# A change to a kernel

A Trainium2 kernel in raw Bass. Each change is traced through the code before it is run; then its result is given, and at the end why.

## The inputs

From the reference program:

~~~python
D_MODEL = 2048
BATCH = 1
SEQ = 256
DEPTH = 2
DEC_BATCH = 8
DEC_SEQ = 4
PAST_LEN = 2048
PAGE_SIZE = 128
N_META = 16
POOL_WINDOWS = (2, 4, 8, 16)
N_POOL_GROUPS = len(POOL_WINDOWS)
POOL_GROUP = D_MODEL // N_POOL_GROUPS
POOL_STATE = max(POOL_WINDOWS) - 1
HEAD_SIZE = 64
N_HEADS = D_MODEL // HEAD_SIZE
DECAY_LORA = max(32, int(round(1.8 * D_MODEL ** 0.5 / 32)) * 32)
AAA_LORA = max(32, int(round(1.8 * D_MODEL ** 0.5 / 32)) * 32)
MV_LORA = max(32, int(round(1.3 * D_MODEL ** 0.5 / 32)) * 32)
GATE_LORA = max(32, int(round(0.6 * D_MODEL ** 0.8 / 32)) * 32)
D_FF = ((8 * D_MODEL // 3 + 127) // 128) * 128
CONV_WIDTH = 3
N_POOL_LAYERS = (DEPTH + 1) // 2
N_RWKV_LAYERS = DEPTH // 2
NORM_EPS = 1e-6
GN_EPS = 64e-5
kernel_name = "poolformer_rwkv7_convffn_hybrid_step"
~~~

The reference program's inputs, by name, type and shape:

~~~text
x_prompt: float32 [1, 256, 2048]
x_sample: float32 [8, 4, 2048]
state_pool: float32 [1, 8, 15, 2048]
state_rwkv_shift: float32 [1, 8, 2048]
state_rwkv_wkv: float32 [1, 8, 32, 64, 64]
state_ffn_conv: float32 [2, 8, 2, 11008]
meta_tokens: float32 [16, 2048]
norm_mix: float32 [2, 2048]
norm_ffn: float32 [2, 2048]
norm_out: float32 [2048]
pool_w: float32 [1, 4, 512, 512]
pool_scale: float32 [1, 2048]
rwkv_mu: float32 [1, 6, 2048]
rwkv_wr: float32 [1, 2048, 2048]
rwkv_wk: float32 [1, 2048, 2048]
rwkv_wv: float32 [1, 2048, 2048]
rwkv_wo: float32 [1, 2048, 2048]
rwkv_w0: float32 [1, 2048]
rwkv_w1: float32 [1, 2048, 96]
rwkv_w2: float32 [1, 96, 2048]
rwkv_a0: float32 [1, 2048]
rwkv_a1: float32 [1, 2048, 96]
rwkv_a2: float32 [1, 96, 2048]
rwkv_v0: float32 [0, 2048]
rwkv_v1: float32 [0, 2048, 64]
rwkv_v2: float32 [0, 64, 2048]
rwkv_g1: float32 [1, 2048, 256]
rwkv_g2: float32 [1, 256, 2048]
rwkv_kk: float32 [1, 2048]
rwkv_ka: float32 [1, 2048]
rwkv_rk: float32 [1, 32, 64]
rwkv_lnw: float32 [1, 2048]
rwkv_lnb: float32 [1, 2048]
ffn_w_in: float32 [2, 2048, 11008]
ffn_conv_w: float32 [2, 3, 11008]
ffn_conv_b: float32 [2, 11008]
ffn_w_out: float32 [2, 5504, 2048]
~~~

## The kernel

This version passes the check below. Parts that the changes do not touch are left out, as marked.

~~~python
import math
import numpy as np
import concourse.bass as bass
from concourse import mybir
D = 2048
N_META, SEQ = 16, 256
PROMPT = N_META + SEQ
NSEQ, TSAMPLE = 8, 4
TOK = PROMPT + NSEQ * TSAMPLE
KT = D // 128
D_FF = 5504
FT = D_FF // 128
LAYERS = 2
POOL_STATE = 15
WINDOWS = (2, 4, 8, 16)
HEADS, HS = 32, 64
PAIRS = HEADS // 2
C = 64
CHUNKS = 5
PADTOK = C * CHUNKS
TAIL = 4 * C
TAILP = PROMPT - TAIL
EXT = 2 + PROMPT + NSEQ * (2 + TSAMPLE)
CONVW = EXT - 2
# ... lines 25 to 28 left out
PEXT = POOL_STATE + PROMPT + NSEQ * (POOL_STATE + TSAMPLE)
PS0 = POOL_STATE + PROMPT
# ... lines 31 to 50 left out
FIRST, COUNT = {}, {}
_g = 0
for _n, _c, _s in PHASES:
    FIRST[_n], COUNT[_n] = _g, _c
    _g += _c
GROUPS = _g
PCOL = {n: 16 * i for i, n in enumerate(
    ["mix0", "ffn0", "mix1", "ffn1", "out", "scale", "mu0", "mu1", "mu2", "mu3", "mu4", "mu5",
# ... lines 59 to 69 stand in the diff
        at, w = CCOL[name]
        out[:, at:at + w] = np.asarray(a, np.float32).reshape(128, w)
    row = np.arange(128) % 64
    t = np.arange(64)
    put("eye", row[:, None] == t[None, :])
    seq = np.where(t < TAILP, 0, 1 + np.minimum((t - TAILP) // TSAMPLE, NSEQ - 1))
    dead = t >= TAILP + NSEQ * TSAMPLE
    for tail in (False, True):
        same = (seq[row][:, None] == seq[None, :]) & ~dead[row][:, None] & ~dead[None, :] if tail else np.ones((128, 64), bool)
        strict = same & (row[:, None] < t[None, :])
        upto = same & (row[:, None] <= t[None, :])
        put("gram_tail" if tail else "gram", np.concatenate([upto, strict], 1))
    lev = []
    for l in range(6):
        m = 1 << l
        r, c = (t[None, :], row[:, None]) if l == 0 else (row[:, None], t[None, :])
        low = (r // (2 * m) == c // (2 * m)) & (r % (2 * m) >= m) & (c % (2 * m) < m)
# ... lines 87 to 95 stand in the diff
class Steps:
    def __init__(self, eng, sem):
        self.eng, self.sem, self.base, self.off = eng, sem, 0, 0
    def done(self, ins):
        ins.then_inc(self.sem, 1)
        self.off += 1
        return ins
    def wait(self):
        self.eng.wait_ge(self.sem, self.base + self.off)
    def enter(self, i, per):
        self.start, self.per = self.base + self.off, per
# ... lines 107 to 110 left out
def build(nc, W_all, L2_all, xT, params, ffnpar, consts, pool_st, shift_st, wkv_st, conv_st,
# ... lines 112 to 114 left out
    top = [(nc.sbuf_base + 63) // 64 * 64]
    def sb(name, shape, dt=f32, at=None):
        ptr = top if at is None else at
        t = nc.alloc_sbuf_tensor_at(name, shape, dt, offset=ptr[0]).ap()
        ptr[0] += (4 * int(np.prod(shape[1:])) + 31) // 32 * 32
        assert ptr[0] <= nc.sbuf_usable_end, (name, ptr[0])
        return t
    RAW = [sb(f"raw{q}", [128, 8 * 128]) for q in range(4)]
    WHI = [sb(f"whi{q}", [128, 8 * 128], f32r) for q in range(4)]
    WLO = [sb(f"wlo{q}", [128, 8 * 128], f32r) for q in range(4)]
    at_hh = list(top)
# ... lines 126 to 136 stand in the diff
    squares, sumsq, meansq, rnorm = [sb(n, [128, TOK]) for n in ("squares", "sumsq", "meansq", "rnorm")]
    ones = sb("ones", [128, 128])
    at_mix = list(top)
    mix = [sb(f"mix{i}", [128, TOK]) for i in range(4)]
    at_x = list(top)
    at_x0 = at_x[0]
# ... lines 143 to 150 stand in the diff
    AHI = sb("act_hi", [128, 16, TOK], f32r, at=at)
    ALO = sb("act_lo", [128, 16, TOK], f32r, at=at)
    uext = [sb(f"uext{i}", [128, EXT], at=at) for i in range(2)]
    conv = [sb(f"conv{i}", [128, CONVW], at=at) for i in range(2)]
    sgate = sb("sgate", [128, CONVW], at=at)
# ... lines 156 to 159 left out
    at = list(top)
# ... lines 161 to 170 left out
    AR = [sb(f"ar{i}", [128, 2, PADTOK], at=at_hh) for i in range(2)]
    TK = [[sb(f"tok_{n}{i}", [128, CHUNKS, C], at=at_hh) for n in "bkv"] for i in range(2)]
    GR = [sb(f"gram{i}", [128, CHUNKS, 2, 2, C], at=at_hh) for i in range(2)]
    X = [sb(f"inv{i}", [128, 2, CHUNKS, C], at=at_hh) for i in range(2)]
# ... lines 175 to 180 left out
        sb(n, [128, PADTOK], at=at_x) for n in ("decay", "nkk", "pinv", "ta", "tb", "tc", "kp", "ppt")]
    SOUT = sb("sout", [128, 9, C], at=at_x)
    BR, KR, VR = [sb(n, [128, PADTOK], at=at_x) for n in ("b_rows", "k_rows", "v_rows")]
# ... lines 184 to 186 left out
    SAX, VX = sb("sax", [128, 9, C], at=at_mix), sb("vx", [128, 9, C], at=at_mix)
# ... lines 188 to 191 left out
    bank = [nc.alloc_psum_tensor(f"bank{i}", [128, 512], f32).ap() for i in range(8)]
    def con(name):
        at_, w = CCOL[name]
        return CON[:, at_:at_ + w]
    def par(name, m):
        return PAR[:, ds(PCOL[name] + m)]
    eye = con("eye")
    mm_ = nc.tensor.matmul
    def sem(name):
        return nc.alloc_semaphore(name)
    raw_loaded = [sem(f"raw_loaded{q}") for q in range(4)]
# ... lines 203 to 218 stand in the diff
    vec_step, act_step, pool_step = sem("vec_step"), sem("act_step"), sem("pool_step")
    RSEMS = """lora_mm gate_mm kksum_mm bonus_mm trans_mm gram_mm gates_ready kp_ready kksq_ready kkroot
        bd_ready ar_ready ar_used at_ready rkk_ready vr_ready bonus_ready gg_ready tok_act tok_vec pend_ready xt2_ready x2_mm
        x2_ready t1_mm t1_ready xup_mm z_mm s0_mm s0a_ready rhs_mm rhs_ready sa_mm sa_ready
        y_mm s_mm sp_ready s_ready y_ready sax_ready vx_ready fin_mm fin_ready mean_mm centered ycsq_ready gram_b_mm
        sout_ready stk_ready trans_bk_mm var_mm var_ready gnroot scaled affine out_ready wkv_stored kkmax_ready z_left ta_ready kr_ready pool_gate act_gate""".split()
    (lora_mm, gate_mm, kksum_mm, bonus_mm, trans_mm, gram_mm, gates_ready, kp_ready, kksq_ready, kkroot,
# ... lines 226 to 229 left out
     kkmax_ready, z_left, ta_ready, kr_ready, pool_gate, act_gate) = [sem(n) for n in RSEMS]
    xset_ready = [sem(f"xset_ready{z}") for z in range(2)]
    s0_loaded = [sem(f"s0_loaded{i}") for i in range(2)]
# ... lines 233 to 252 left out
    def b_read(m, tile):
        half = 3 + tile // 8
        return {"a": 4 * (G["kl"] + W_GROUP) + half, "g": 4 * (G["kl"] + A_GROUP) + half,
                "v": 4 * (G["kl"] + G_GROUP) + 4, "r": end("kl")}.get(m)
    def operand(m):
        return {"k": (HHI, HLO), "r": (HHI1, HLO1)}.get(m, (BHI, BLO))
    def shifted(tt, ts, link, k0, k1):
        k = slice(k0, k1)
# ... lines 261 to 275 stand in the diff
        return not isinstance(t, int) or t + 2 < PAIRS
    def made(n):
        return min(n, PAIRS) if isinstance(n, int) else n
# ... lines 279 to 300 left out
    G = FIRST
    def end(name):
        return 4 * (FIRST[name] + COUNT[name])
    def prompt(t):
        return t[..., 0:PROMPT]
    def samples(t):
        return t[:, PROMPT:TOK].rearrange("p (b e) -> p b e", b=NSEQ)
    def ext_samples(t, n):
        return t[:, n + PROMPT:].rearrange("p (b e) -> p b e", b=NSEQ)
# ... lines 310 to 319 left out
    with nc.Block() as block:
        @block.sync
        def _(sp):
            def load_group(G_, name, behind=wlo_ready):
                sizes = SIZES[name]
                for q in range(4):
                    if behind is not None:
                        sp.wait_ge(behind, 4 * G_ + (q - 3))
                    sp.dma_start(RAW[q][:, 0:sizes[q] * 128], W_all[4 * G_ + q, :, 0:sizes[q] * 128])\
                        .then_inc(raw_loaded[q], 16)
            def load_rest(name, first=1):
                with sp.Fori(0, COUNT[name] - first) as g:
                    load_group(G[name] + first + g, name)
# ... lines 333 to 349 stand in the diff
                    sp.wait_ge(pool_stored, 16)
                    sp.wait_ge(unit_used, end("pool"))
                else:
                    sp.wait_ge(x_done, X_BEFORE[3])
                    sp.wait_ge(wkv_stored, 16 * PAIRS)
                load_mlp(layer)
                load_rest(first)
# ... lines 357 to 362 left out
            sp.wait_ge(ulast_saved, 2 * FT + 1)
# ... lines 364 to 377 left out
            for i in range(2):
                sp.dma_start(S0[i], wkv_st[i].rearrange("p (b n) -> p b n", b=NSEQ)).then_inc(s0_loaded[i], 16)
            sp.wait_ge(gg_ready, 1)
            sp.dma_start(L2[0], L2_all[2]).then_inc(l2_loaded[0], 16)
            def pair_io(p, i, weights=True, states=True):
# ... lines 383 to 387 left out
                if states:
                    sp.dma_start(S0[1 - i], wkv_st[p + 1].rearrange("p (b n) -> p b n", b=NSEQ)).then_inc(s0_loaded[1 - i], 16)
# ... lines 390 to 408 left out
        def _(pe):
# ... lines 410 to 413 left out
            def accumulate(G_, ab, name, hi, lo, free=True, rows=None):
                sizes = SIZES[name][2 * ab:2 * ab + 2]
                for i in range(2):
# ... lines 417 to 420 left out
                    for j in range(sizes[i]):
# ... lines 422 to 425 left out
                        mm = three(bank[ab][:, 0:hi.shape[2]], WHI[q][:, w], WLO[q][:, w], hi[:, k, :], lo[:, k, :],
                                   k == 0, k == sum(sizes) - 1)
                    mm.then_inc(unit_used, 1)
            def both(G_, hi, lo, rows):
                pe.wait_ge(wlo_ready, 4 * G_ + 3)
                if G_ > 2:
                    pe.wait_ge(a_free, G_ - 2)
                    pe.wait_ge(b_free, G_ - 2)
                for k in range(KT):
                    if k == 8:
                        pe.wait_ge(wlo_ready, 4 * G_ + 4)
                    pe.wait_ge(rows[0], rows[1] + k + 1)
                    for ab in range(2):
                        q, w = 2 * ab + k // 8, slice(128 * (k % 8), 128 * (k % 8) + 128)
                        mm = three(bank[ab][:, 0:hi.shape[2]], WHI[q][:, w], WLO[q][:, w], hi[:, k, :], lo[:, k, :],
                                   k == 0, k == KT - 1)
                        if k == 7 and ab == 0:
                            mm.then_inc(unit_used, 1)
                        if k == KT - 1:
                            mm.then_inc(unit_used, 1 + ab)
            def run(name, hi, lo, rows=None, start=0):
# ... lines 447 to 449 left out
                elif rows is not None:
# ... lines 451 to 453 left out
                    accumulate(G[name], 1, name, hi, lo)
                    start = 1
                with pe.Fori(0, COUNT[name] - start) as g:
                    for ab in range(2):
                        accumulate(G[name] + start + g, ab, name, hi, lo)
            def norm_sum(i):
                pe.wait_ge(sq_done, KT * i)
                live = slice(NORM0[i], TOK)
                mm_(bank[7][:, live], ones, sumsq[:, live], start=True, stop=True).then_inc(sums_done, 1)
            pe.wait_ge(ones_set, 1)
# ... lines 464 to 474 stand in the diff
                    for i in range(2):
                        for c in range(4):
                            w = slice(128 * (4 * i + c), 128 * (4 * i + c) + 128)
# ... lines 478 to 484 stand in the diff
                for s in range(3):
                    run(f"in{layer}{s}", *((HHI1, HLO1) if layer else (HHI, HLO)),
                        (h_ready, H_BEFORE[f"ffn{layer}"]) if s == 0 else None)
                    run(f"out{layer}{s}", *((AHI1, ALO1) if layer else (AHI, ALO)), (act_ready, FT * layer + SEG0[s]))
            mlp(0)
            norm_sum(2)
            for g in range(COUNT["kl"]):
                if g in (0, G_GROUP):
                    m = KL[2 * g][0]
                    both(G["kl"] + g, *operand(m), (h_ready, H_BEFORE[MIXES[m]]))
# ... lines 495 to 502 left out
            def heads(out, weights, moving, start=True, stop=True):
                for a in range(2):
                    r = slice(HS * a, HS * a + HS)
                    mm = mm_(out(r), weights(r), moving(r), start=start, stop=stop, skip_group_check=True)
# ... lines 507 to 509 left out
            def turned(dst, src):
                for c in range(CHUNKS):
                    mm = heads(lambda r: dst[r, C * c:C * c + C], lambda r: src[r, C * c:C * c + C], lambda r: eye[r, :])
                return mm
            def iteration(t, par, operands=True, inverse=True, chain=True, finish=True):
                n, m, j = t + 1, 1 - par, t - 1
                def t1_products(l, z):
# ... lines 517 to 524 left out
                    for i, c in enumerate(level_chunks(l, z)):
                        mm = heads(lambda r: bank[2 + z][r, C * i:C * i + C], lambda r: GR[par][r, c, 0, 1, :],
                                   lambda r: X[par][r, 0, c, :])
                    mm.then_inc(t1_mm, 1)
                def update_products(l, z):
# ... lines 530 to 535 left out
                    for i, c in enumerate(cs):
# ... lines 537 to 539 left out
                        mm = heads(lambda r: bank[4 + z][r, at:at + C], lambda r: T1[r, c, :], lambda r: X[par][r, 1, c, :])
                    mm.then_inc(xup_mm, 1)
                def stored_states():
                    pe.wait_ge(s0_loaded[m], by_parity(j, m))
                    pe.wait_ge(tok_vec, made(t + 1))
                    for b in range(NSEQ):
                        a, z = TAILP + TSAMPLE * b, TAILP + TSAMPLE * (b + 1)
                        mm = heads(lambda r: bank[0][r, TAIL:TAIL + 2 * C].rearrange("p (w t) -> p w t", w=2)[:, :, a:z],
# ... lines 548 to 551 left out
                def rows_of_state(c):
# ... lines 553 to 562 left out
                    if c < CHUNKS - 1:
                        mm = heads(lambda r: bank[1][r, 0:C], lambda r: AR[m][r, 1, C * c:C * c + C], lambda r: SS[r, :], start=False)
                    else:
                        heads(lambda r: bank[1][r, 0:C], lambda r: AT[m][r, :], lambda r: SS[r, :], start=False, stop=False)
                        mm = heads(lambda r: bank[1][r, 0:C], lambda r: S0A[r, :], lambda r: eye[r, :], start=False)
                    mm.then_inc(rhs_mm, 1)
                def early_products(c):
# ... lines 570 to 576 left out
                    if c:
                        w = C if c < CHUNKS - 1 else TAILP
                        mm = heads(lambda r: y(r, w), lambda r: SS[r, :], lambda r: AR[m][r, 0, C * c:C * c + w], start=False)
# ... lines 580 to 584 left out
                def late_products(c):
# ... lines 586 to 588 left out
                    mm = heads(lambda r: bank[0][r, C * c:C * c + C], lambda r: SA[r, :], lambda r: GR[m][r, c, 0, 0, :], start=False)
# ... lines 590 to 622 left out
                if operands:
                    pe.wait_ge(ar_ready, n + 1)
                    gram = lambda dst, at, rows, c: heads(lambda r: dst[r, at:at + 2 * C], lambda r: rows[r, C * c:C * c + C],
# ... lines 626 to 633 left out
                    for c in range(4):
                        mm = gram(bank[4], 2 * C * c, KR, c)
                    mm.then_inc(gram_mm, 1)
# ... lines 637 to 654 left out
                if chain:
# ... lines 656 to 659 left out
                    for lo, hi, dst in ((1, 9, bank[1][:, 0:NSEQ * C]), (0, 1, bank[3][:, 4 * C:5 * C])):
                        heads(lambda r: dst[r], lambda r: TK[m][0][r, CHUNKS - 1, :], lambda r: SAX[r, lo:hi, :], stop=False)
                        mm = heads(lambda r: dst[r], lambda r: TK[m][1][r, CHUNKS - 1, :], lambda r: VX[r, lo:hi, :], start=False)
                    mm.then_inc(fin_mm, 1)
                    pe.wait_ge(ycsq_ready, j + 1)
                    head_sums(bank[7], SQ).then_inc(var_mm, 1)
                if operands:
                    pe.wait_ge(bonus_ready, n + 1)
                    turned(bank[5], BR)
                    turned(bank[6], KR).then_inc(trans_bk_mm, 1)
# ... lines 670 to 675 stand in the diff
            for t in range(FIRST_STAGE, PAIRS + 2):
                iteration(t, t % 2, operands=-1 <= t < PAIRS - 1, inverse=0 <= t < PAIRS, chain=1 <= t <= PAIRS, finish=t >= 2)
            run("o", HHI1, HLO1, (h_ready, H_BEFORE["o"]))
            mlp(1)
            norm_sum(4)
        @block.scalar
        def _(act):
            steps = Steps(act, act_step)
# ... lines 684 to 691 stand in the diff
                act.wait_ge(ms_done, i + 1)
                activation(rnorm[:, live], meansq[:, live], ACT.Sqrt).then_inc(root_done, 1)
            def split_rows(key, src, free, between=None):
                hi, row = (HHI1, ROW0) if key in ("mu0", "o") else (HHI, 0)
# ... lines 696 to 698 left out
                act.wait_ge(unit_used, free)
                def four_tiles(k):
                    for i in range(4):
                        if n0 is not None:
                            act.wait_ge(mix_ready, n0 + 4 * k + (i + 1))
                        activation(hi[:, 4 * k + i, :], src(4 * k + i, i)[:, row:], ACT.Copy).then_inc(hhi_ready, 1)
# ... lines 705 to 710 left out
            def residual_rows(layer, lo, hi):
                for k in range(lo, hi):
                    act.wait_ge(x_done, X_BEFORE[1 + 2 * layer] - KT + k + 1)
                    act.wait_ge(unit_used, end("o") - (1 if k < 8 else 0) if layer else 2 * (k // 4) + 2)
                    activation((HHI, HHI1)[layer][:, k, :], x[:, k, ROW0 if layer else 0:], ACT.Copy,
                               scale=par(f"ffn{layer}", k)).then_inc(hhi_ready, 1)
            def two_rows(m, p):
# ... lines 718 to 720 left out
                if p % 4 == 0 and m != "w":
                    act.wait_ge(unit_used, b_read(m, 2 * p))
                for k in (2 * p, 2 * p + 1):
                    act.wait_ge(mix_ready, n0 + k + 1)
                    activation(hi[:, k, :], mix[k % 4][:, row:], ACT.Copy).then_inc(hhi_ready, 1)
# ... lines 726 to 739 left out
            def evac(name, G_, i, g):
# ... lines 741 to 744 left out
                elif name in "rv":
# ... lines 746 to 748 left out
                    dst = {"r": r_all, "v": v_all}[name]
                    row = first_row(name)
                    activation(dst[:, 2 * g + i, row:], bank[i][:, 0:TOK - row], ACT.Copy).then_inc((a_free, b_free)[i], 1)
                elif name == "kl":
                    act.wait_ge(unit_used, 4 * G_ + 2 * i + 2)
                    m, col = KL[2 * g + i]
                    free, src = (a_free, b_free)[i], bank[i][:, 0:TOK]
# ... lines 756 to 763 left out
            def iteration(t, par_, operands=True, inverse=True, chain=True, finish=True):
# ... lines 765 to 772 left out
                for s_ in range(LV):
# ... lines 774 to 810 left out
                    if chain and s_ == CHUNKS - 1:
                        act.wait_ge(*((at_ready, t + 1) if inverse else (out_ready, t - 2)))
                        act.wait_ge(y_mm, j + 1)
                        activation(YY[m], bank[0][:, 0:TOK], ACT.Copy).then_inc(y_ready, 1)
                if ahead(t):
                    if operands:
                        act.wait_ge(bonus_mm, n + 1)
                    act.sem_inc(act_gate, 1)
                    activation(TB[:, 0:TOK], k_all[:, n + 1, :], ACT.Square, scale=par("kk", n + 1)).then_inc(kksq_ready, 1)
# ... lines 820 to 829 left out
                if chain:
                    act.wait_ge(var_mm, j + 1)
                    activation(SD, bank[7][:, 0:TOK], ACT.Ln, scale=1.0 / HS, bias=GN_EPS).then_inc(var_ready, 1)
# ... lines 833 to 836 left out
                if operands:
                    act.wait_ge(trans_bk_mm, n + 1)
                    for i in range(2):
                        ins = activation(TK[m][i], bank[5 + i][:, 0:PADTOK].rearrange("p (c t) -> p c t", c=CHUNKS), ACT.Copy)
                    ins.then_inc(tok_act, 1)
                    act.wait_ge(gate_mm, n + 1)
                    act.sem_inc(act_gate, 1)
                    activation(k_all[:, n, :], bank[7][:, 0:TOK], ACT.Copy).then_inc(gg_ready, 1)
            decay_bias = 0.5 * DECAY_SCALE
            def square(k):
                activation(mix[k % 4], x[:, k, :], ACT.Square).then_inc(squared, 1)
            def square_pooled(k):
                act.wait_ge(x_done, k + 1)
# ... lines 850 to 871 stand in the diff
                    norm_root(1)
                elif name == "in10":
                    residual_rows(1, 8, KT)
# ... lines 875 to 879 left out
            for name in NAMES[1:]:
                g0, n = G[name], COUNT[name]
# ... lines 882 to 890 left out
                if name == "kl":
# ... lines 892 to 894 left out
                    activation(shlast[:, :, 1:9], h[:, :, PROMPT + TSAMPLE - 1:TOK:TSAMPLE], ACT.Copy).then_inc(shlast_ready, 1)
# ... lines 896 to 915 left out
        def _(vec):
            steps = Steps(vec, vec_step)
            tt, ts, stt = nc.vector.tensor_tensor, nc.vector.tensor_scalar, nc.vector.scalar_tensor_tensor
            def link(ins):
                steps.done(ins)
                steps.wait()
            def split(G_, name, q):
                n = SIZES[name][q] * 128
                vec.wait_ge(whi_ready, 4 * G_ + q + 1)
                tt(WLO[q][:, 0:n], RAW[q][:, 0:n], WHI[q][:, 0:n].bitcast(f32), ALU.subtract).then_inc(wlo_ready, 1)
# ... lines 926 to 960 left out
            def residual_rests(layer, lo, hi):
                n0 = H_BEFORE[f"ffn{layer}"]
                for k in range(lo, hi):
                    vec.wait_ge(hhi_ready, n0 + k + 1)
                    stt((HLO, HLO1)[layer][:, k, :], x[:, k, ROW0 if layer else 0:], par(f"ffn{layer}", k),
                        (HHI, HHI1)[layer][:, k, :].bitcast(f32), ALU.mult, ALU.subtract).then_inc(h_ready, 1)
# ... lines 967 to 1023 left out
            def iteration(t, par_, operands=True, inverse=True, chain=True, finish=True):
# ... lines 1025 to 1029 left out
                lev = lambda l, k: over(con("lev")[:, C * l:C * l + C], k)
# ... lines 1031 to 1040 left out
                def rows():
# ... lines 1042 to 1074 left out
                if operands:
# ... lines 1076 to 1079 left out
                    for z, d in zip(starts(AR[m][:, 1, :]), starts(NKK)):
                        ins = copy(z, d)
                    ins.then_inc(ar_ready, 1)
                    vec.wait_ge(kr_ready, n + 1)
                    tt(KP[:, T], KP[:, T], k_all[:, n, T], ALU.mult).then_inc(kp_ready, 1)
                    vec.wait_ge(kp_ready, n + 1)
                    tt(KR, KP, PIN, ALU.mult).then_inc(bd_ready, 1)
                    stt(TB[:, T], r_all[:, n, :], par("rk", n), KP[:, T], ALU.mult, ALU.mult).then_inc(rkk_ready, 1)
# ... lines 1088 to 1094 left out
                    tt(X[m][:, 1, :, :], left, lev(0, CHUNKS), ALU.mult).then_inc(xt2_ready, 1)
                    vec.wait_ge(gram_mm, n + 1)
                    tt(GR[m][:, 0:4, 1, :, :], four(bank[4]), pairs("gram", 4), ALU.mult).then_inc(stk_ready, 1)
                    vec.wait_ge(bonus_mm, n + 1)
                    tt(r_all[:, n, :], bank[5][:, T], v_all[:, n, T], ALU.mult).then_inc(bonus_ready, 1)
                if chain:
                    vec.wait_ge(mean_mm, j + 1)
                    stt(YY[m], bank[7][:, T], -1.0 / HS, YY[m], ALU.mult, ALU.add).then_inc(centered, 1)
                if ahead(t):
                    vec.wait_ge(kksum_mm, n + 2)
                    ts(TC[:, T], bank[3][:, T], NORM_FLOOR, None, ALU.max).then_inc(kkmax_ready, 1)
# ... lines 1106 to 1108 left out
                if chain:
                    if later(j):
                        vec.wait_ge(wkv_stored, 16 * j)
                    vec.wait_ge(fin_mm, j + 1)
                    tt(SOUT[:, 1:9, :], bank[1].rearrange("p (b v) -> p b v", b=NSEQ), S0[m], ALU.add)
                    tt(SOUT[:, 0, :], bank[3][:, 4 * C:5 * C], SS, ALU.add).then_inc(sout_ready, 1)
            for s_ in (*conv_ready, gated):
# ... lines 1116 to 1131 stand in the diff
                    m = 8 * g + 2 * q + i
                    stt(x[:, m, :], bank[2 * q + i][:, 0:TOK], par("scale", m), x[:, m, :], ALU.mult, ALU.add)\
# ... lines 1134 to 1172 stand in the diff
                if prev:
                    last = COUNT[prev] - 1
                    split(g0, name, 0)
                    up_rows(prev, g0 - 1, 0, last)
                    split(g0, name, 1)
                    evac(prev, g0 - 1, 0, last)
                    split(g0, name, 2)
                    up_rows(prev, g0 - 1, 1, last)
                    if name == "in10":
                        residual_rests(1, 0, 8)
# ... lines 1183 to 1233 left out
        def _(pool):
            steps = Steps(pool, pool_step)
            def square_sums(i):
# ... lines 1237 to 1239 left out
                with pool.Fori(0, KT) as k:
# ... lines 1241 to 1248 left out
                    pool.sem_inc(sq_done, 1)
                steps.leave(KT)
            def mlp_rows(layer):
# ... lines 1252 to 1254 left out
                if layer == 0:
                    for i in range(2):
                        ins = nc.gpsimd.memset(uext[i][:, 0:2], 0.0)
# ... lines 1258 to 1260 left out
                with pool.Fori(0, FT) as j:
                    n = FT * layer + j
                    for i in range(2):
                        col = FT * i + j
                        pool.wait_ge(conv_ready[i], n + 1)
                        nc.gpsimd.tensor_copy(u_samples(uext[i], layer)[:, :, 0:2],
                                              prefix[:, ds(col), :].rearrange("p o (b e) -> p (o b) e", b=NSEQ)).then_inc(prefix_set[i], 1)
                        pool.wait_ge(u_ready, 2 * n + i + 1)
                        nc.gpsimd.tensor_copy(ulast[:, ds(col), 0:2], uext[i][:, p:p + 2].rearrange("p (o b) -> p o b", o=1))
# ... lines 1270 to 1286 stand in the diff
                pool.wait_ge(squared, KT + k + 1)
                steps.done(nc.gpsimd.tensor_tensor(sumsq, sumsq, mix[k % 4], ALU.add))
                steps.wait()
                pool.sem_inc(sq_done, 1)
# ... lines 1291 to 1294 left out
            shifted(nc.gpsimd.tensor_tensor, nc.gpsimd.tensor_scalar, pool_link, XX_SPLIT, KT)
            pool.sem_inc(xx_ready, 1)
# ... lines 1297 to 1301 left out
            pool.wait_ge(unit_used, end("v"))
            for t in (r_all[:, :, 0:ROW0], *[b[:, TOK:] for b in (DEC, PIN, KP, VR)]):
                nc.gpsimd.memset(t, 0.0)
            pool.wait_ge(unit_used, end("r"))
            for b in (*[a[:, :, TOK:] for a in AR], *AT, S0A):
                ins = nc.gpsimd.memset(b, 0.0)
            steps.done(ins)
            steps.wait()
            pool.sem_inc(chunk_clear, 1)
            pool.wait_ge(b_free, G["o"] - 2)
# ... lines 1312 to 1350 left out
def lay_out(v):
# ... lines 1352 to 1368 left out
    for grp in range(4):
# ... lines 1370 to 1378 left out
    first = {"k": columns(f["rwkv_wk"][0]), "w": columns(widened(f["rwkv_w1"][0])),
# ... lines 1380 to 1387 left out
    rows = np.concatenate([f["meta_tokens"], f["x_prompt"][0], f["x_sample"].reshape(-1, D)], 0)
# ... lines 1389 to 1391 left out
    par = np.stack(vecs).reshape(len(vecs), KT, 128).transpose(2, 0, 1).reshape(128, NPAR)
# ... lines 1393 to 1406 left out
INPUTS = ["W_all", "L2_all", "xT", "params", "ffnpar", "consts", "pool_st", "shift_st", "wkv_st", "conv_st"]
# ... lines 1408 to 1414 left out
    ins = [nc.dram_tensor(n, arrays[n].shape, f32, kind="ExternalInput").ap() for n in INPUTS]
# ... lines 1416 to 1431 left out
~~~

## The check

Each version is built for the chip and then run in the instruction-level simulator with its race detector on. The run must end, and the outputs must be finite and agree with the reference within bounds. A version can fail by a data race, a semaphore race, a deadlock, NaN or inf, wrong values, a read of memory that it has not written, or a refusal by the build. The simulator fills memory that was never written with NaN and refuses most reads of bytes that still belong to an earlier tile.

## Change 1, to the kernel above

~~~diff
--- before.py
+++ after.py
@@ -59,11 +59,10 @@
      "w0", "a0", "kk", "ka", "lnw", "lnb", "rk"])}
 NPAR = 16 * len(PCOL)
 CCOL, _at = {}, 0
-for _n, _w in [("eye", C), ("gram", 2 * C), ("gram_tail", 2 * C), ("lev", 6 * C), ("seq", 9), ("rcnt", 4 * TOK)]:
+for _n, _w in [("eye", C), ("gram", 2 * C), ("gram_tail", 2 * C), ("lev", 6 * C), ("seq", 9), ("wcnt", 4 * 16)]:
     CCOL[_n] = (_at, _w)
     _at += _w
 NCON = _at
-NRES = CCOL["rcnt"][0]
 def constants():
     out = np.zeros((128, NCON), np.float32)
     def put(name, a):
@@ -87,9 +86,8 @@
         lev.append(low + (row[:, None] == t[None, :]))
     put("lev", np.concatenate(lev, 1))
     put("seq", (seq[row][:, None] == np.arange(9)[None, :]) & ~dead[row][:, None])
-    tok = np.arange(TOK)
-    cnt = np.stack([np.where(tok < PROMPT, np.minimum(w, tok + 1), w) for w in WINDOWS])
-    put("rcnt", np.tile((np.float32(1) / cnt.astype(np.float32)).reshape(1, -1), (128, 1)))
+    first = np.stack([np.float32(w) * (np.float32(1) / np.minimum(w, np.arange(16) + 1).astype(np.float32)) for w in WINDOWS])
+    put("wcnt", np.tile(first.reshape(1, -1), (128, 1)))
     return out
 def ds(i, n=1):
     return slice(i, i + n) if isinstance(i, int) else bass.ds(i, n)
@@ -126,11 +124,12 @@
     pdiff_all = sb("pdiff", [128, KT, TOK], at=list(top))
     HHI = sb("h_hi", [128, KT, TOK], f32r)
     at_hl = list(top)
+    xg = sb("xg", [128, KT, TOK], at=list(top))
     HLO = sb("h_lo", [128, KT, TOK], f32r)
     HHI1 = sb("h_hi1", [128, KT, ROWS1 + 2], f32r, at=list(at_hh))[:, :, 0:ROWS1]
     HLO1 = sb("h_lo1", [128, KT, ROWS1 + 2], f32r, at=at_hl)[:, :, 0:ROWS1]
     PAR = sb("par", [128, NPAR])
-    CON = sb("con", [128, NRES])
+    CON = sb("con", [128, NCON])
     w0_half, a0_half, ka_half, ka_rest, kk_neg = [
         sb(n, [128, KT]) for n in ("w0_half", "a0_half", "ka_half", "ka_rest", "kk_neg")]
     at_sq = list(top)
@@ -143,8 +142,9 @@
     x = sb("x", [128, KT, TOK])
     at = list(top)
     pext = sb("pext", [128, KT, PEXT], at=at)
-    win = [sb(f"win{i}", [128, 4, PEXT], at=at) for i in range(5)]
-    rcnt = sb("rcnt", [128, 4, TOK], at=at)
+    win = [sb(f"win{i}", [128, 4, PEXT], at=at) for i in range(2)]
+    sums = sb("sums", [128, KT, NSEQ * TSAMPLE], at=at)
+    PW = sb("pool_weights", [128, 8, 8 * 128], at=at)
     at = list(top)
     AHI1 = sb("act_hi1", [128, 16, KEPT], f32r, at=list(at))
     ALO1 = sb("act_lo1", [128, 16, KEPT], f32r, at=[at[0] + 4 * 16 * TOK])
@@ -203,16 +203,17 @@
     (whi_ready, wlo_ready, unit_used, a_free, b_free, in_loaded, pst_loaded, ffn_loaded, shift_loaded,
      pool_stored, conv0_stored, shift_stored, stored, x_done, sq_done, sums_done, ms_done, root_done,
      mix_ready, hhi_ready, h_ready, h0_ready, pdiff_ready, pool_evac,
-     pool_clear, u_ready, c0_ready, silu_ready, gated, acthi_ready, act_ready, ulast_saved,
+     pool_clear, par_loaded, xg_ready, u_ready, c0_ready, silu_ready, gated, acthi_ready, act_ready, ulast_saved,
      hid_ready, spilled, refilled, chunk_clear, out_tile, shlast_ready) = [
         sem(n) for n in """whi_ready wlo_ready unit_used a_free b_free in_loaded pst_loaded ffn_loaded
         shift_loaded pool_stored conv0_stored shift_stored stored x_done sq_done sums_done ms_done root_done
         mix_ready hhi_ready h_ready h0_ready pdiff_ready pool_evac
-        pool_clear u_ready c0_ready silu_ready gated acthi_ready act_ready ulast_saved
+        pool_clear par_loaded xg_ready u_ready c0_ready silu_ready gated acthi_ready act_ready ulast_saved
         hid_ready spilled refilled chunk_clear out_tile shlast_ready""".split()]
     ones_set, xx_ready = sem("ones_set"), sem("xx_ready")
     x_loaded = [sem(f"x_loaded{i}") for i in range(4)]
-    squared, sq_used, pooled_norm, win_ready = [sem(n) for n in ("squared", "sq_used", "pooled_norm", "win_ready")]
+    squared, sq_used, pw_loaded0 = [sem(n) for n in ("squared", "sq_used", "pw_loaded0")]
+    pw_loaded = [pw_loaded0, sem("pw_loaded1")]
     prefix_set = [sem(f"prefix_set{i}") for i in range(2)]
     conv_ready = [sem(f"conv_ready{i}") for i in range(2)]
     l2_loaded = [sem(f"l2_loaded{i}") for i in range(2)]
@@ -261,15 +262,28 @@
         tt(xx[:, k, 1:TOK], h[:, k, 0:TOK - 1], h[:, k, 1:TOK], ALU.subtract)
         link(ts(xx[:, k, 0], h[:, k, 0], -1.0, None, ALU.mult))
         link(tt(xx[:, k, PROMPT:TOK:TSAMPLE], shprev[:, k, :], h[:, k, PROMPT:TOK:TSAMPLE], ALU.subtract))
-    def windows(tt, grp, bufs, link):
+    def prompt_windows(tt, grp, link):
         src, n = pext[:, 4 * grp:4 * grp + 4, :], 0
         for s in range(grp + 1):
             d = 1 << s
-            dst = bufs[s % 2]
+            dst = win[s % 2]
             n += d
-            link(tt(dst[:, :, n:PEXT], src[:, :, n:PEXT], src[:, :, n - d:PEXT - d], ALU.add))
+            link(tt(dst[:, :, n:PS0], src[:, :, n:PS0], src[:, :, n - d:PS0 - d], ALU.add))
             src = dst
         return src
+    def by_sample(t):
+        return t.rearrange("p k (b e) -> p k b e", b=NSEQ)
+    def state_windows(tt, grp, link):
+        src, n = pext[:, 4 * grp:4 * grp + 4, :], 0
+        for s in range(grp):
+            d = 1 << s
+            dst = win[s % 2]
+            n += d
+            link(tt(dst[:, :, PS0 + n:PEXT], src[:, :, PS0 + n:PEXT], src[:, :, PS0 + n - d:PEXT - d], ALU.add))
+            src = dst
+        d, rows = 1 << grp, by_sample(src[:, :, PS0:PEXT])
+        link(tt(by_sample(sums[:, 4 * grp:4 * grp + 4, :]), rows[..., POOL_STATE:], rows[..., POOL_STATE - d:POOL_STATE + TSAMPLE - d],
+                ALU.add))
     def later(n):
         return not isinstance(n, int) or n > 0
     def ahead(t):
@@ -333,17 +347,16 @@
             def load_mlp(layer):
                 sp.dma_start(prefix, conv_st[layer]).then_inc(ffn_loaded, 16)
                 sp.dma_start(fpar, ffnpar[layer]).then_inc(ffn_loaded, 16)
+            sp.dma_start(PAR, params).then_inc(par_loaded, 16)
             for i in range(4):
                 sp.dma_start(x[:, 4 * i:4 * i + 4, :], xT[:, 4 * i:4 * i + 4, :]).then_inc(x_loaded[i], 16)
-            sp.dma_start(PAR, params).then_inc(in_loaded, 16)
-            sp.dma_start(CON, consts[:, 0:NRES]).then_inc(in_loaded, 16)
-            sp.dma_start(rcnt, consts[:, NRES:].rearrange("p (g t) -> p g t", g=4)).then_inc(pst_loaded, 16)
-            sp.dma_start(pext[:, :, POOL_STATE + PROMPT:], pool_st).then_inc(pst_loaded, 16)
-            load_group(0, "pool", None)
-            load_group(1, "pool", unit_used)
+            sp.dma_start(pext[:, :, PS0:], pool_st).then_inc(pst_loaded, 16)
+            sp.dma_start(CON, consts).then_inc(in_loaded, 16)
+            for g in range(2):
+                sp.dma_start(PW[:, 4 * g:4 * g + 4, :], W_all[4 * g:4 * g + 4].rearrange("q p n -> p q n")).then_inc(pw_loaded[g], 16)
             def mlp_loads(layer):
                 first = f"in{layer}0"
-                load_group(G[first], first, wlo_ready if layer else unit_used)
+                load_group(G[first], first, wlo_ready if layer else None)
                 if layer == 0:
                     sp.wait_ge(pdiff_ready, 4)
                     sp.dma_start(pool_out, pext[:, :, PROMPT:]).then_inc(pool_stored, 16)
@@ -464,11 +477,10 @@
             for k in range(KT):
                 pe.wait_ge(squared, k + 1)
                 mm_(bank[7][:, 0:TOK], ones, mix[k % 4], start=k == 0, stop=k == KT - 1).then_inc(sq_used, 1)
-            pe.wait_ge(in_loaded, 32)
             for g in range(2):
+                pe.wait_ge(pw_loaded[g], 16)
                 for q in range(4):
                     grp = 2 * g + q // 2
-                    pe.wait_ge(raw_loaded[q], 16 * g + 16)
                     pe.wait_ge(pdiff_ready, grp + 1)
                     if g:
                         pe.wait_ge(pool_evac, 2 * q + 2)
@@ -478,7 +490,7 @@
                             k = 4 * grp + c
                             if g == 0 and q == 3 and i == 1 and c == 0:
                                 pe.wait_ge(ms_done, 1)
-                            mm = mm_(bank[2 * q + i][:, 0:TOK], RAW[q][:, w], pdiff_all[:, k, :], start=c == 0, stop=c == 3)
+                            mm = mm_(bank[2 * q + i][:, 0:TOK], PW[:, 4 * g + q, w], pdiff_all[:, k, :], start=c == 0, stop=c == 3)
                     mm.then_inc(unit_used, 1)
             pe.wait_ge(pool_evac, 16)
             def mlp(layer):
@@ -670,6 +682,7 @@
                     pe.wait_ge(*((var_ready, j + 1) if chain else (ta_ready, n + 1)))
                     mm_(bank[7][:, 0:TOK], L2[m][:, 256:384], hidden[:, 2, :], start=True, stop=False)
                     mm_(bank[7][:, 0:TOK], L2[m][:, 384:512], hidden[:, 3, :], start=False, stop=True).then_inc(gate_mm, 1)
+            pe.wait_ge(in_loaded, 16)
             pe.wait_ge(hid_ready, 4)
             pe.wait_ge(a_free, G["o"] - 2)
             pe.wait_ge(b_free, G["o"] - 2)
@@ -684,8 +697,9 @@
             activation = nc.scalar.activation
             def split(G_, name, q):
                 n = SIZES[name][q] * 128
-                act.wait_ge(raw_loaded[q], 16 * G_ + 16)
-                act.wait_ge(unit_used, 4 * G_ + (q - 3))
+                act.wait_ge(raw_loaded[q], 16 * G_ - 16)
+                if name != "in00" or not isinstance(G_, int) or G_ > G["in00"]:
+                    act.wait_ge(unit_used, 4 * G_ + (q - 3))
                 activation(WHI[q][:, 0:n], RAW[q][:, 0:n], ACT.Copy).then_inc(whi_ready, 1)
             def norm_root(i):
                 live = slice(NORM0[i], TOK)
@@ -850,22 +864,31 @@
                 if k >= 4:
                     act.wait_ge(sq_done, k - 3)
                 square(k)
+            def scaled_x(k):
+                activation(xg[:, k, :], x[:, k, :], ACT.Copy, scale=par("mix0", k)).then_inc(xg_ready, 1)
+            act.wait_ge(ones_set, 1)
+            activation(sgate[:, 0:1], ones[:, 0:1], ACT.Sqrt)
+            act.wait_ge(par_loaded, 16)
             for k in range(KT):
                 act.wait_ge(x_loaded[k // 4], 16)
                 if k >= 4:
                     act.wait_ge(sq_used, k - 3)
                 square(k)
-            act.wait_ge(in_loaded, 32)
+                if k >= 4:
+                    scaled_x(k - 4)
+            scaled_x(KT - 4)
             norm_root(0)
+            for k in range(KT - 3, KT):
+                scaled_x(k)
             act.sem_inc(whi_ready, end("pool"))
+            act.wait_ge(in_loaded, 16)
+            for q in range(4):
+                split(G["in00"], "in00", q)
             act.wait_ge(sq_used, KT)
-            for k in range(8):
-                square_pooled(k)
             for q in range(4):
-                square_pooled(8 + 2 * q)
-                square_pooled(9 + 2 * q)
+                for k in range(4 * q, 4 * q + 4):
+                    square_pooled(k)
                 residual_rows(0, 4 * q, 4 * q + 4)
-                split(G["in00"], "in00", q)
             prev = None
             def transition(name):
                 if name == "in00":
@@ -1116,16 +1139,19 @@
                 vec.sem_inc(s_, 1)
             vec.sem_inc(mix_ready, KT)
             nc.vector.memset(ones, 1.0).then_inc(ones_set, 1)
-            vec.wait_ge(in_loaded, 32)
+            vec.wait_ge(par_loaded, 16)
             ts(w0_half, PAR[:, PCOL["w0"]:PCOL["w0"] + KT], 0.5, None, ALU.mult)
             ts(a0_half, PAR[:, PCOL["a0"]:PCOL["a0"] + KT], 0.5, None, ALU.mult)
             ts(ka_half, PAR[:, PCOL["ka"]:PCOL["ka"] + KT], 0.5, None, ALU.mult)
             ts(ka_rest, PAR[:, PCOL["ka"]:PCOL["ka"] + KT], -0.5, 1.0, ALU.mult, ALU.add)
             link(ts(kk_neg, PAR[:, PCOL["kk"]:PCOL["kk"] + KT], -1.0, None, ALU.mult))
             vec.sem_inc(wlo_ready, end("pool"))
+            vec.wait_ge(pst_loaded, 16)
+            for grp in range(4):
+                state_windows(tt, grp, link)
             norm_scale(0)
-            vec.wait_ge(pst_loaded, 32)
             vec.wait_ge(pool_clear, 1)
+            vec.wait_ge(in_loaded, 16)
             def pooled_x(g, q):
                 vec.wait_ge(unit_used, 4 * g + q + 1)
                 for i in range(2):
@@ -1134,39 +1160,45 @@
                         .then_inc(pool_evac, 1)
                     vec.wait_ge(pool_evac, m + 1)
                     vec.sem_inc(x_done, 1)
-            for grp in (3, 2, 0, 1):
-                for k in range(4 * grp, 4 * grp + 4):
-                    stt(pext[:, k, POOL_STATE:POOL_STATE + PROMPT], prompt(x[:, k, :]), par("mix0", k), prompt(rnorm), ALU.mult, ALU.mult)
-                    ins = stt(ext_samples(pext[:, k, :], POOL_STATE)[:, :, POOL_STATE:], samples(x[:, k, :]),
-                              par("mix0", k), samples(rnorm), ALU.mult, ALU.mult)
-                ins.then_inc(pooled_norm, 1)
-            vec.wait_ge(pooled_norm, 4)
+            new_rows = by_sample(pext[:, :, PS0:PEXT])[..., POOL_STATE:]
+            row_sums = by_sample(sums)
+            def sample_sums():
+                vec.wait_ge(xg_ready, KT)
+                link(tt(new_rows, by_sample(xg[:, :, PROMPT:TOK]),
+                        rnorm[:, PROMPT:TOK].rearrange("p (o b e) -> p o b e", o=1, b=NSEQ).broadcast_to([128, KT, NSEQ, TSAMPLE]), ALU.mult))
+                for t in range(TSAMPLE):
+                    now = row_sums[:, 4:, :, t:]
+                    link(tt(now, now, new_rows[:, 4:, :, t:t + 1].broadcast_to([128, KT - 4, NSEQ, TSAMPLE - t]), ALU.add))
+                link(tt(row_sums[:, 0:4], row_sums[:, 0:4], new_rows[:, 0:4], ALU.add))
+                link(tt(row_sums[:, 0:4, :, 1:], row_sums[:, 0:4, :, 1:], new_rows[:, 0:4, :, 0:TSAMPLE - 1], ALU.add))
             for grp in range(4):
-                if grp < 2:
-                    src = windows(tt, grp, win, link)
-                else:
-                    vec.wait_ge(win_ready, 4 - grp)
-                    src = win[4] if grp == 3 else win[3]
-                hh = pext[:, 4 * grp:4 * grp + 4, :]
-                rc = rcnt[:, grp:grp + 1, :].broadcast_to([128, 4, TOK])
-                pdiff = pdiff_all[:, 4 * grp:4 * grp + 4, :]
-                tt(pdiff[:, :, 0:PROMPT], src[:, :, POOL_STATE:POOL_STATE + PROMPT], rc[:, :, 0:PROMPT], ALU.mult)
-                for k in range(4):
-                    ins = ts(samples(pdiff[:, k, :]), ext_samples(src[:, k, :], POOL_STATE)[:, :, POOL_STATE:],
-                             1.0 / WINDOWS[grp], None, ALU.mult)
-                link(ins)
-                tt(pdiff[:, :, 0:PROMPT], pdiff[:, :, 0:PROMPT], hh[:, :, POOL_STATE:POOL_STATE + PROMPT], ALU.subtract)
-                for k in range(4):
-                    ins = tt(samples(pdiff[:, k, :]), samples(pdiff[:, k, :]),
-                             ext_samples(hh[:, k, :], POOL_STATE)[:, :, POOL_STATE:], ALU.subtract)
-                ins.then_inc(pdiff_ready, 1)
-                if grp in (1, 2):
-                    pooled_x(0, 2 * grp - 2)
-                    pooled_x(0, 2 * grp - 1)
-            for q in range(4):
-                pooled_x(1, q)
-                residual_rests(0, 4 * q, 4 * q + 4)
+                ks = slice(4 * grp, 4 * grp + 4)
+                hh, pdiff = pext[:, ks, :], pdiff_all[:, ks, :]
+                vec.wait_ge(xg_ready, 4 * grp + 4)
+                link(tt(hh[:, :, POOL_STATE:PS0], xg[:, ks, 0:PROMPT],
+                        rnorm[:, 0:PROMPT].rearrange("p (o t) -> p o t", o=1).broadcast_to([128, 4, PROMPT]), ALU.mult))
+                src = prompt_windows(tt, grp, link)
+                head = src[:, :, POOL_STATE:POOL_STATE + 16]
+                link(tt(head, head, con("wcnt")[:, 16 * grp:16 * grp + 16].rearrange("p (o t) -> p o t", o=1).broadcast_to([128, 4, 16]),
+                        ALU.mult))
+                stt(pdiff[:, :, 0:PROMPT], src[:, :, POOL_STATE:PS0], 1.0 / WINDOWS[grp], hh[:, :, POOL_STATE:PS0], ALU.mult, ALU.subtract)
+                if grp == 0:
+                    sample_sums()
+                stt(by_sample(pdiff[:, :, PROMPT:TOK]), row_sums[:, ks], 1.0 / WINDOWS[grp], new_rows[:, ks], ALU.mult, ALU.subtract)\
+                    .then_inc(pdiff_ready, 1)
+                if grp >= 2:
+                    pooled_x(0, 2 * grp - 4)
+                    pooled_x(0, 2 * grp - 3)
+            for q in range(3):
                 split(G["in00"], "in00", q)
+            residual_rests(0, 0, 4)
+            pooled_x(1, 0)
+            pooled_x(1, 1)
+            residual_rests(0, 4, 8)
+            pooled_x(1, 2)
+            pooled_x(1, 3)
+            split(G["in00"], "in00", 3)
+            residual_rests(0, 8, KT)
             prev = None
             for name in NAMES[1:]:
                 g0, n = G[name], COUNT[name]
@@ -1270,17 +1302,12 @@
                         nc.gpsimd.tensor_copy(ulast[:, ds(col), 2:18].rearrange("p o (b e) -> p (o b) e", b=NSEQ),
                                               u_samples(uext[i], layer)[:, :, 4:6]).then_inc(ulast_saved, 1)
             pool.sem_inc(ulast_saved, 1)
-            pool.wait_ge(in_loaded, 32)
             steps.done(nc.gpsimd.memset(pext[:, :, 0:POOL_STATE], 0.0))
             steps.wait()
             pool.sem_inc(pool_clear, 1)
             def pool_link(ins):
                 steps.done(ins)
                 steps.wait()
-            for grp in (3, 2):
-                pool.wait_ge(pooled_norm, 4 - grp)
-                windows(nc.gpsimd.tensor_tensor, grp, (win[2], win[4]) if grp == 3 else (win[3], win[2]), pool_link)
-                pool.sem_inc(win_ready, 1)
             steps.done(nc.gpsimd.memset(sumsq, 0.0))
             steps.wait()
             for k in range(KT):
~~~

### Trace

1. Hunks in order.
- Constants: `rcnt` (4*TOK) becomes `wcnt` (4*16); `NRES` goes and the `put` call of `rcnt` is rewritten.
- SBUF: `xg` shares HLO's bytes and CON is NCON wide. After `x`, `win` drops to 2 buffers, `rcnt` goes, and `sums` and `PW` come.
- Semaphores: `par_loaded`, `xg_ready` and `pw_loaded` are new; `pooled_norm` and `win_ready` go.
- `windows` splits into `prompt_windows` and `state_windows`.
- sync: PAR first on `par_loaded`, CON on `in_loaded`, pool weights into PW; the in00 load waits for nothing.
- PE: pool matmuls read PW, and the `in_loaded` wait moves to before the chain.
- scalar: `split` counts `16 * G_ - 16`; there is a dummy Sqrt into `sgate`, plus `scaled_x` and a new order.
- vector: state sums come early, and pooling and splits are rewritten.
- pool engine: loses its `in_loaded` wait and its window sums.

2. Does `raw_loaded` still count right? The pool phase holds 2 groups, since `accumulate` and `both` use four units per group and PE runs `range(2)`. So G["in00"]=2. RAW is first loaded for in00, giving 16 per q, and `16*2-16` = 16. Group 3 needs 32, its second load. Its sync wait is `wlo_ready` >= 12+q-3 = 9+q, and vector's base of 8 plus q+1 splits is 9+q. The count closes.

3. Does dropping the `unit_used` wait for in00 expose WHI? The pool phase now reads PW and writes no WHI, and in00 is WHI's first writer. WHI lies before `at_hh`, so `pdiff_all` does not overlap it. That closes it.

4. Is `whi_ready` clean? `act.sem_inc(whi_ready, end("pool"))` adds 8 before the four splits, which make 9 to 12. Vector waits for 9+q. Fine.

5. Are `pdiff_all` and HHI ordered? `residual_rows(0, ...)` waits `unit_used` >= 2*(k//4)+2. For k=0 that is 2, both units of group 0; for k=15 it is 8. Rows coincide tile by tile, so each write follows the last matmul reading it.

6. Are `xg` and HLO ordered? Scalar writes tile k and increments `xg_ready`. `sample_sums` waits for KT=16, so every scalar write is seen by vector during group 0. Vector's reads of `xg` end in `link`, and `residual_rests` follows on the same engine. Closed.

7. Does the pool order deadlock? PE g=0 units 0 to 3 need `pdiff_ready` 1,1,2,2. Vector runs groups 0 and 1 without waiting on PE, then `pooled_x(0,0)` and `(0,1)` at group 2, giving `pool_evac` 4. `pooled_x(0,2)` and `(0,3)` at group 3 give 8. PE g=1 q=3 needs 8. `residual_rests(0,0,4)` needs scalar through k=3, thus `x_done` 4, already reached. The q=2 trip on scalar needs `x_done` 12, which `pooled_x(1,0)` and `(1,1)` supply before `residual_rests(0,8,KT)`. No cycle shows.

8. Are the window sums right? For group 0 (w=2), `state_windows` makes no loop pass, d=1, rows `[15:]` + `[14:18]`. The new-row slots 15 to 18 enter the sum before they have been written: `pool_st` is the destination fill `pext[:, :, PS0:]`, width 8*19=152, so those slots are filled by the DMA, if with zeros. Row t=0 gives state 14. `sample_sums` adds new row t, and row t-1 for t>=1, which is w=2. For group 3, d=8 and the inner sum is 8 wide, so row t holds 16 positions, t to t+15, with zeros for the new rows; the loop adds new rows up to t. Correct if the DRAM slots are zero, which lies in omitted `lay_out` lines; the passing code loaded the same width but overwrote them. That the earlier layout holds zeros there cannot be confirmed.

9. What about cross-sample leakage in intermediate sums? Position 15+t needs reach back to t, inside the sample's own 19 rows, so no leak.

10. New operands: `scaled_x` is a scalar Copy with a per-partition scale, its PAR covered by `par_loaded`. `wcnt` is read after vector's `in_loaded` 16. PE reads `eye` only after the new `in_loaded` wait in the printed lines. The pool engine's printed memset does not touch CON.

11. Whose bytes does the dummy `activation(sgate[:, 0:1], ones[:, 0:1], ACT.Sqrt)` write? These two layouts start at the same `top` after `x`.
Layout A: pext 16*439*4 = 28096; win 4*439*4 = 7024, rounded to 7040, two make 14080, end 42176; sums 16*32*4 = 2048, end 44224; PW from 44224.
Layout B (`at = list(top)` again): AHI 16*304*4 = 19456, ALO the same, end 38912; uext 322*4 = 1288, rounded to 1312, two, end 41536; conv 320*4 = 1280, two, end 44096; `sgate` starts at 44096.
So `sgate[:, 0:1]` is bytes 44096 to 44100, inside `sums` (42176 to 44224). Offset 1920 is element 480 = 15*32 + 0, that is `sums[:, 15, 0]`. PW is not touched.

12. Is that write ordered against vector's? Scalar: `act.wait_ge(ones_set, 1)`, then the Sqrt, which has no increment of its own. Vector: `ones_set` is raised, then waits on `par_loaded`, its own step semaphore and `pst_loaded` 16, then `state_windows(tt, grp, link)` for four groups. Group 3 writes `sums[:, 12:16, :]`, which includes `[:, 15, 0]`. `par_loaded` and `pst_loaded` come from sync DMAs issued with no wait on scalar. `norm_scale(0)`, which needs the norm chain through scalar, and `xg_ready` come only after the state sums.

13. Could another path order it? `ones_set` orders vector's memset before scalar's write, the wrong direction: vector's later tt is not before the Sqrt either. The Trainium skill's overview page says the engines have their own instruction streams and synchronize only through semaphores. Thus neither write happens before the other. In time the Sqrt probably lands first and is overwritten, so values would survive, but nothing orders the two.

14. Space: growth after `x` is 76992 against 28096+35200+4864 = 68160, less than 9 KiB. The printed allocations before it come to about 122 KB, so this lies several KiB below the usable limit.

15. Ranking: the unordered pair of writes to `sums[:, 15, 0]` exists on every schedule and comes near the kernel's start, before any output. The zero-slot question of step 8 is only an unseen line and would show later. The forecast is a data race between scalar's warm-up write into `sgate` and vector's group-3 state sum.

Verdict before the run: it fails with a data race (chance of passing: 7 in 100).

### Result

The version was refused by the build.

~~~text
AssertionError: scalar_tensor_tensor: in1 lowers to [[7024, 128], [439, 4], [19, 8], [1, 4]], which has 3 free dimensions of more than one element; the compiler back end takes at most two besides the partition dimension (contiguous dimensions merge: slice or rearrange the operand so that they do, or issue one scalar_tensor_tensor per outer index) (the compiler back end: "ScalarTensorTensor instruction requires 2D or 3D inputs")
  line 1445, in kernel: build(nc, *ins, *outs, spill)
  line 938, in build: @block.vector
  line 1187, in _: stt(by_sample(pdiff[:, :, PROMPT:TOK]), row_sums[:, ks], 1.0 / WINDOWS[grp], new_rows[:, ks], ALU.mult, ALU.subtract)\
~~~

## Trying a fix

The message refuses `in1` of one `scalar_tensor_tensor`, which the change added. `new_rows[:, ks]` has four tiles 439 apart, eight samples 19 apart and four rows. Only 4 of each 19 slots are taken, and 439 is not 19*8, so nothing merges and three free dimensions remain; two are allowed. The `pdiff` and `row_sums` operands merge, since 32 = 8*4. The other printed calls of this instruction have at most two, and the `tensor_tensor` calls before it built. One call per tile drops the tile dimension and keeps the arithmetic; a staging copy would need space. The refusal also hid the race of steps 11 to 13: `sgate[:, 0:1]` is the bytes of `sums[:, 15, 0]`. The warm-up Sqrt must write elsewhere; `rnorm[:, 0:1]` is scalar's own until `norm_root(0)` replaces it.

~~~diff
--- before.py
+++ after.py
@@ -868,5 +868,5 @@
                 activation(xg[:, k, :], x[:, k, :], ACT.Copy, scale=par("mix0", k)).then_inc(xg_ready, 1)
             act.wait_ge(ones_set, 1)
-            activation(sgate[:, 0:1], ones[:, 0:1], ACT.Sqrt)
+            activation(rnorm[:, 0:1], ones[:, 0:1], ACT.Sqrt)
             act.wait_ge(par_loaded, 16)
             for k in range(KT):
@@ -1185,6 +1185,8 @@
                 if grp == 0:
                     sample_sums()
-                stt(by_sample(pdiff[:, :, PROMPT:TOK]), row_sums[:, ks], 1.0 / WINDOWS[grp], new_rows[:, ks], ALU.mult, ALU.subtract)\
-                    .then_inc(pdiff_ready, 1)
+                for k in range(4):
+                    ins = stt(samples(pdiff[:, k, :]), row_sums[:, 4 * grp + k], 1.0 / WINDOWS[grp], new_rows[:, 4 * grp + k],
+                              ALU.mult, ALU.subtract)
+                ins.then_inc(pdiff_ready, 1)
                 if grp >= 2:
                     pooled_x(0, 2 * grp - 4)
~~~

Each call now has two free dimensions, 8 by 4, and the last of the four raises `pdiff_ready`, so its count stays one per group. The warm-up write comes before scalar's `squared` increments, on which `norm_root(0)` waits through PE and `ms_done`; no printed reader of `rnorm` comes earlier. No space is added. The remaining risks are the zero slots of `pool_st` in step 8 and left-out waits for buffers that moved, such as `uext`. A pass is more likely than not. Chance of passing: 71 in 100.

The patched version passed the check.

The pass confirms that the four calls per group are accepted and that the outputs agree; the patched version was not run on a chip. The patch cures the fault for the check. It gives up only the single call per group: 16 calls take the place of 4. A dense tile for the new rows would also keep within the limit, but it would need space. No run tested the `rnorm` hunk alone. That scalar alone owns `rnorm[:, 0:1]` until `norm_root(0)` rests partly on left-out lines.

## Why change 1 failed

The rule comes from the message: after contiguous dimensions merge, each `scalar_tensor_tensor` operand may keep two free dimensions. Before the change, the code took one tile `k` per call, which left samples by rows.

The patch also mends a second fault, which no run showed. Tiles placed at the same bytes need a semaphore between writes by two engines, whichever name each engine uses. Before the change, scalar had no warm-up write there.

On a chip. The build refuses this version, so no program exists and nothing reaches a chip.

The trace in hindsight. Step 10 fell short. What it states holds, but it set out to judge the new operands, looked at the scalar Copy, `wcnt` and `eye`, and never wrote out the patterns of the new `stt` call over `ks`. The strides follow from `PEXT` and `by_sample`. The limit itself comes from the message.

The arithmetic of steps 11 to 13 recounts correctly: `sgate[:, 0:1]` lies at offset 44096, on `sums[:, 15, 0]`, with no printed order against the state sums. No run showed that race: the build stopped first, and the patched version, which writes `rnorm[:, 0:1]` instead, no longer has the pair. Step 15 forecast the race as the result, which was wrong: a refusal by the build comes before any schedule. The pass bears out values for which step 8 needed zeros in the new-row slots.

To carry over. When a change adds a `scalar_tensor_tensor` call, or alters the operands of one, write each operand as [step, count] pairs, merge the contiguous ones, and check that no more than two free dimensions remain.
